# A change to a kernel

A Trainium2 kernel in Tile. Each change is traced through the code before it is run; then its result is given, and at the end why.

## The inputs

From the reference program:

~~~python
D_MODEL = 1024
BATCH = 1
SEQ = 1024
DEPTH = 1
HEAD_DIM = 64
N_FOX_HEADS = 8
N_SB_HEADS = 8
FOX_WIDTH = N_FOX_HEADS * HEAD_DIM
SB_WIDTH = N_SB_HEADS * HEAD_DIM
MIX_WIDTH = FOX_WIDTH + SB_WIDTH
IN_COLS = 3 * FOX_WIDTH + 3 * SB_WIDTH + N_FOX_HEADS
Q_BLOCK = 128
N_MEM = 256
N_MEM_HEADS = 4
MEM_HEAD_DIM = D_MODEL // N_MEM_HEADS
D_FF = ((8 * D_MODEL // 3 + 255) // 256) * 256
CONV_WIDTH = 3
EPS = 1e-6
kernel_name = "hybrid_fox_stickbreak_memxattn_convffn"
_drawn_inputs = setup_inputs
def setup_inputs(seed: int = 0) -> dict:
    key = jax.random.key(seed)
    ks = jax.random.split(key, 24)
    f32 = jnp.float32
    def nrm(k, shape, fan_in):
        return jax.random.normal(k, shape, f32) * (fan_in ** -0.5)
    def gain(k, shape):
        return 1.0 + 0.02 * jax.random.normal(k, shape, f32)
    return {
        "x": jax.random.normal(ks[0], (BATCH, SEQ, D_MODEL), f32),
        "mem": jax.random.normal(ks[1], (BATCH, N_MEM, D_MODEL), f32),
        "attn_norm_g": gain(ks[2], (DEPTH, D_MODEL)),
        "w_in": nrm(ks[3], (DEPTH, D_MODEL, IN_COLS), D_MODEL),
        "b_forget": jnp.linspace(1.0, 6.0, N_FOX_HEADS, dtype=f32)[None, :]
                    + 0.1 * jax.random.normal(ks[4], (DEPTH, N_FOX_HEADS), f32),
        "fox_out_g": gain(ks[5], (DEPTH, FOX_WIDTH)),
        "sb_out_g": gain(ks[6], (DEPTH, SB_WIDTH)),
        "w_out": nrm(ks[7], (DEPTH, MIX_WIDTH, D_MODEL), MIX_WIDTH),
        "xattn_norm_g": gain(ks[8], (DEPTH, D_MODEL)),
        "mem_norm_g": gain(ks[9], (DEPTH, D_MODEL)),
        "w_mq": nrm(ks[10], (DEPTH, D_MODEL, D_MODEL), D_MODEL),
        "w_mkv": nrm(ks[11], (DEPTH, D_MODEL, 2 * D_MODEL), D_MODEL),
        "w_mo": nrm(ks[12], (DEPTH, D_MODEL, D_MODEL), D_MODEL),
        "ffn_norm_g": gain(ks[13], (DEPTH, D_MODEL)),
        "w_up": nrm(ks[14], (DEPTH, D_MODEL, 2 * D_FF), D_MODEL),
        "conv_w": nrm(ks[15], (DEPTH, CONV_WIDTH, 2 * D_FF), CONV_WIDTH),
        "conv_b": 0.02 * jax.random.normal(ks[16], (DEPTH, 2 * D_FF), f32),
        "w_down": nrm(ks[17], (DEPTH, D_FF, D_MODEL), D_FF),
        "final_norm_g": gain(ks[18], (D_MODEL,)),
    }
def setup_inputs(seed=0):
    import zlib
    import numpy as np
    out = dict(_drawn_inputs(seed))
    spreads = {}
    factors = {'attn_norm_g': 2.669,
     'fox_out_g': 5.226,
     'sb_out_g': 5.088,
     'xattn_norm_g': 8.0,
     'mem_norm_g': 8.0,
     'ffn_norm_g': 4.772,
     'conv_b': 4.984,
     'final_norm_g': 2.903}
    for name, (base, spread) in spreads.items():
        noise = np.random.default_rng([zlib.crc32(name.encode()), seed]).standard_normal(out[name].shape)
        drawn = base * np.exp(spread * noise) if base else spread * noise
        out[name] = __import__('jax').numpy.asarray(drawn.astype(out[name].dtype))
    for name, factor in factors.items():
        out[name] = (out[name] * factor).astype(out[name].dtype)
    return out
~~~

## The kernel

This version passes the check below. Parts that the changes do not touch are left out, as marked.

~~~python
from bisect import insort
from contextlib import ExitStack
from heapq import heappop, heappush
import concourse.bass as bass
import concourse.tile as tile
from concourse import mybir
from concourse._compat import with_exitstack
from concourse.masks import make_identity
F32 = mybir.dt.float32
F32R = mybir.dt.float32r
BF16 = mybir.dt.bfloat16
AF = mybir.ActivationFunctionType
# ... lines 13 to 16 left out
P = 128
D = 1024
KC = D // P
S = 1024
TB = S // P
# ... lines 22 to 36 left out
class Step:
    def __init__(self, eng, length, f, after, take, give, at, late, lock, behind, seq):
        self.eng, self.length, self.f, self.after = eng, length, f, after
        self.take, self.give, self.at, self.late, self.lock, self.behind, self.seq = take, give, at, late, lock, behind, seq
        self.begin = self.end = None
class Plan:
    def __init__(self, bufs, ahead=None):
        self.bufs, self.steps, self.emitted, self.ahead = dict(bufs), [], 0, ahead
    def add(self, eng, length, f, after=(), take=(), give=(), at=0.0, late=200, lock=False,
            behind=None):
        s = Step(eng, length, f, list(after), list(take), list(give), at, late, lock, behind,
                 len(self.steps))
        self.steps.append(s)
        return s
# ... lines 51 to 60 left out
    def run(self):
        left = self.steps[self.emitted:]
        due = {e: [] for e in ("PE", "ACT", "DVE", "POOL", "DMA")}
        free, locked = dict.fromkeys(due, 0.0), dict.fromkeys(due, 0.0)
        followers, missing, order, ending = {}, {}, [], []
        for s in left:
            fore = [p for p in s.after if p.end is None]
# ... lines 68 to 73 left out
        while len(order) < len(left):
# ... lines 75 to 77 left out
            for eng, q in due.items():
                if free[eng] > now:
                    continue
                for n, (_, _, ready, s) in enumerate(q):
                    if ready > now or s.behind is not None and s.behind.begin is None:
# ... lines 83 to 89 left out
                    slow = s.lock and other and locked[other] > now
# ... lines 91 to 93 left out
                    if s.lock:
# ... lines 95 to 98 left out
                    heappush(events, s.end + s.late)
                    for f in followers.get(s.seq, ()):
                        missing[f.seq] -= 1
                        if not missing[f.seq]:
                            insort(due[f.eng], (f.at, f.seq, max(p.end + p.late * (self.ahead is None or p.eng != f.eng) for p in f.after), f))
# ... lines 104 to 114 left out
def hybrid_block(ctx, tc, x, mem, w, wf, pcol, bfg, fing, out):
    nc = tc.nc
    V, A, G, T = nc.vector, nc.scalar, nc.gpsimd, nc.tensor
# ... lines 118 to 147 left out
    def make_w(rp, wp):
        def get(i, eng=G, later=None):
            hi = wp.tile([P, 1024], F32R, tag="whi", name=f"whi{i}")
            lo = wp.tile([P, 1024], F32R, tag="wlo", name=f"wlo{i}")
            for c in (slice(0, 512), slice(512, 1024)):
                raw = rp.tile([P, 512], F32, tag="wraw", name=f"wraw{i}", bufs=3)
                in_turn("load", lambda: nc.sync.dma_start(raw, w[i, :, c]))
                if eng is A:
                    A.activation(hi[:, c], raw, AF.Copy)
                else:
                    in_turn("high", lambda: G.tensor_scalar(out=hi[:, c], in0=raw, scalar1=1.0, scalar2=0.0,
                                                            op0=ALU.mult, op1=ALU.add))
                def low(c=c, raw=raw):
                    in_turn("low", lambda: V.tensor_tensor(lo[:, c], raw, hi[:, c].bitcast(F32), op=ALU.subtract))
                if later is None:
                    low()
                else:
                    later.append(low)
            return hi, lo
# ... lines 167 to 171 left out
    def split(hi, lo, ps, scale):
        if isinstance(scale, float):
            A.activation(hi, ps, AF.Copy, scale=scale)
        else:
            A.activation(hi, ps, AF.Identity, scale=scale)
        V.scalar_tensor_tensor(out=lo, in0=ps, scalar=scale, in1=hi.bitcast(F32),
                               op0=ALU.mult, op1=ALU.subtract)
    def norm_half(src_tiles, gcol, hi, lo, pst, wk, n=4, tags=(("T", 2),), xtag="xn", eng=V, then=()):
# ... lines 180 to 190 left out
                G.tensor_scalar(out=t, in0=xs, scalar1=rs[:, j:j + 1], scalar2=0.0, op0=ALU.mult, op1=ALU.add)
            xn.append(t)
        if then:
            last_w["low"] = i_
        for f in then:
            f()
        for kc in range(KC):
            tg, nb = tags[kc % len(tags)]
            pt = pst.tile([P, 512], F32, tag=tg, name="ptn", bufs=nb)
            for j in range(n):
                T.transpose(pt[:, j * P:(j + 1) * P], xn[j][:, kc * P:(kc + 1) * P], ident)
            split(hi[kc], lo[kc], pt[:, :n * P], col(gcol + kc))
    ti = 0
    wp = ctx.enter_context(tc.tile_pool(name="wp", bufs=2, reuse_waits="tile"))
    getw = make_w(wp, wp)
    slot_pool = {}
    ta = ctx.enter_context(tc.tile_pool(name="ta", bufs=1, reuse_waits="tile"))
    pad = ctx.enter_context(tc.tile_pool(name="pad", bufs=1, side="right"))
    V.memset(pad.tile([P, 56], F32, name="pad"), 0.0)
    tb_ = ctx.enter_context(tc.tile_pool(name="tb", bufs=1, side="right", reuse_waits="tile"))
    sqp = ctx.enter_context(tc.tile_pool(name="sqp", bufs=1, reuse_waits="tile"))
    slot_pool.update({0: ta, 3: ta, 1: tb_, 2: tb_})
    def slot(k, nm, kc=KC, dt=F32R):
        t = slot_pool[k].tile([P, 4096], dt, tag=f"t{k}", name=nm)
        return t.rearrange("p (k c) -> p k c", k=kc)
    qkp = {"f": ctx.enter_context(tc.tile_pool(name="qkf", bufs=2, reuse_waits="tile"))}
    vp = ctx.enter_context(tc.tile_pool(name="vp", bufs=3, reuse_waits="tile"))
    def slot_list(k, nm, kc=KC):
        t = slot(k, nm, kc)
        return [t[:, i, :] for i in range(kc)]
    def half(k, l, nm):
        return slot_list(k, nm + "h"), slot_list(l, nm + "l")
    def eight(nm, n):
        t = [qkp["f"].tile([P, 1024], F32R, tag=g, name=f"{nm}_{g}{i}", bufs=b)
             for g, b, i in (("q", 2, 0), ("q", 2, 1), ("k1", 2, 0), ("k1", 2, 1), ("k20", 1, 0))]
        v5 = vp.tile([P, 2, 1024], F32R, tag="v", name=nm + "_v0")
        v7 = vp.tile([P, 2, 1024], F32R, tag="v", name=nm + "_v1")
        t += [v5[:, 0, :], v5[:, 1, :], v7[:, 0, :]]
        w_ = 4096 // n
        t = [x_[:, c:c + w_] for x_ in t for c in range(0, 1024, w_)]
        return t[:n], t[n:]
    att = ExitStack()
    ps = att.enter_context(tc.tile_pool(name="ps", bufs=2, space=PSUM, reuse_waits="tile"))
    first_w, later = [], []
    hT = [half(0, 1, "h1_0"), half(2, 3, "h1_1")]
    with tc.tile_pool(name="nx", bufs=4, side="right", reuse_waits="tile") as nx:
        for th in range(2):
            xt = []
            for j in range(4):
                t = nx.tile([P, D], F32, tag="xin", name="xin")
                nc.sync.dma_start(t, x[(4 * th + j) * P:(4 * th + j + 1) * P, :])
                xt.append(t)
                if th == 0 and j % 2 == 1:
                    first_w.append(getw(ti, later=later))
# ... lines 245 to 261 left out
    qkp["s"] = att.enter_context(tc.tile_pool(name="qks", bufs=2, reuse_waits="tile"))
    pp = att.enter_context(tc.tile_pool(name="pp", bufs=1, reuse_waits="tile"))
    sw = att.enter_context(tc.tile_pool(name="sw", bufs=2, reuse_waits="tile"))
    def forget():
        wfr = sw.tile([P, 512], F32, tag="ost", name="wfr")[:, :8 * KC].rearrange("p (k c) -> p k c", k=KC)
        wft = sw.tile([P, 512], F32R, tag="ost", name="wft")
        wfh, wfl = [wft[:, i * 8 * KC:(i + 1) * 8 * KC].rearrange("p (k c) -> p k c", k=KC) for i in range(2)]
        nc.scalar.dma_start(wfr, wf)
        A.activation(wfh, wfr, AF.Copy)
        V.tensor_tensor(wfl, wfr, wfh.bitcast(F32), op=ALU.subtract)
        fz = sw.tile([8, S], F32, tag="aw", name="fz")
        fe = sw.tile([8, S], F32, tag="aw", name="fe")
        fc = pp.tile([8, S], F32, tag="p7", name="fc")
        for th in range(2):
            pf = ps.tile([P, 512], F32, tag="P", name="pf")
            for kc in range(KC):
                mm3(pf[:8, :], (wfh[:, kc, :], wfl[:, kc, :]),
                    (hT[th][0][kc], hT[th][1][kc]), kc == 0, kc == KC - 1)
            A.activation(fz[:, th * 512:(th + 1) * 512], pf[:8, :], AF.Identity, bias=bf)
        A.activation(fe, fz, AF.Abs)
        A.activation(fe, fe, AF.Exp, scale=-1.0)
        A.activation(fe, fe, AF.Ln, bias=1.0)
        V.tensor_scalar(out=fz, in0=fz, scalar1=-1.0, scalar2=0.0, op0=ALU.mult, op1=ALU.max)
        V.tensor_tensor_scan(out=fc, data0=fz, data1=fe, initial=0.0, op0=ALU.add, op1=ALU.add)
        nc.sync.dma_start(negc_d, fc)
# ... lines 287 to 293 stand in the diff
    def act(n):
        return 45 + n * 0.93
# ... lines 296 to 301 stand in the diff
            t["raw"] = sw.tile([P, 1024], F32, tag="aw", name=f"wraw{i}")
            nc.sync.dma_start(t["raw"], w[i])
        l_ = plan.add(DMA, 1800, load, [d_ for grp in groups[-4:] for d_ in grp.done], ["aw"], at=at, late=1800)
        out_ = []
        for n in range(2):
            tag, bufs = ("tl", NL) if key[1] + n < 2 else ("ost", 2)
            def high(n=n):
                t["hi"].append(sw.tile([P, 512], F32R, tag="pth", name=f"whi{i}", bufs=NT))
                A.activation(t["hi"][n], t["raw"][:, n * 512:(n + 1) * 512], AF.Copy)
            def low(n=n, tag=tag, bufs=bufs):
                t["lo"].append(sw.tile([P, 512], F32R, tag="ptl" if tag == "tl" else tag, name=f"wlo{i}", bufs=bufs))
                V.tensor_tensor(t["lo"][n], t["raw"][:, n * 512:(n + 1) * 512], t["hi"][n].bitcast(F32), op=ALU.subtract)
            h_ = plan.add(ACT, act(512), high, [l_] + chain[3] + out_[-2:-1], ["th"], at=at)
            out_ += [h_, plan.add(DVE, dve(512), low, [h_], [tag], at=at, lock=True)]
        return out_
# ... lines 317 to 325 stand in the diff
                    t["hi"] = wp.tile([P, 1024], F32R, tag="whi", name=f"whi{i}")
                A.activation(t["hi"][:, c], t["raw", n], AF.Copy)
            def low(n=n, c=c):
                if n == 0:
                    t["lo"] = wp.tile([P, 1024], F32R, tag="wlo", name=f"wlo{i}")
# ... lines 331 to 340 stand in the diff
        return [weights[i][a].rearrange("p (k c) -> p k c", k=k) for a in ("hi", "lo")]
    vdone, qkdone, rowdone = {}, {}, {}
    line = []
    def proj_v(pr, wi, pace, ready=None):
        pvs = {}
        def products(tb, k, kc0):
            if k == 0 and kc0 == 0:
                pvs[tb] = ps.tile([P, 512], F32, tag="P", name="pv")
            th, o = tb // 4, (tb % 4) * P
            wt = parts(wi + k, 4)
            for kc in (4 * k + kc0, 4 * k + kc0 + 1):
                mm3(pvs[tb][:, :256], (hT[th][0][kc][:, o:o + P], hT[th][1][kc][:, o:o + P]),
                    [t[:, kc % 4, :] for t in wt], kc == 0, kc == KC - 1)
        def high(tb):
            if pr not in vts:
                vts[pr] = [vp.tile([P, TB, 2, 2 * HD], F32R, tag="v", name=f"v{pr}{a}") for a in range(2)]
            p4 = pvs[tb][:, :256].rearrange("p (h d) -> p h d", h=4)
            for a in range(2):
                A.activation(vts[pr][a][:, tb, :, :HD], p4[:, 2 * a:2 * a + 2, :], AF.Copy)
        def low(tb):
            p4 = pvs[tb][:, :256].rearrange("p (h d) -> p h d", h=4)
            for a in range(2):
                V.tensor_tensor(vts[pr][a][:, tb, :, HD:], p4[:, 2 * a:2 * a + 2, :],
                                vts[pr][a][:, tb, :, :HD].bitcast(F32), op=ALU.subtract)
        h_ = []
        for tbs in ((0, 1), (2,), (3,), (4,), (5,), (6, 7)):
            for k in range(2):
                for tb in tbs:
                    for kc0 in (0, 2):
                        at = pace(6 * mm(256))
                        last = k == 1 and tb == 7 and kc0 == 2
                        line.append(plan.add(PE, 6 * mm(256), lambda tb=tb, k=k, kc0=kc0: products(tb, k, kc0),
                                             line[-1:] + ready[k], ["P"] * (k == 0 and kc0 == 0),
                                             ["hi", "hi", "lo", "lo"] * last, at=at))
                    if k == 1:
                        x_ = plan.add(ACT, 2 * act(128), lambda tb=tb: high(tb), [line[-1]] + h_,
                                      ["v", "v"] * (tb == 0), at=at - E_LEAD)
                        h_ = [x_]
                        vdone[pr, tb] = plan.add(DVE, 2 * dve(128), lambda tb=tb: low(tb), [x_], [], ["P"], at=at - E_LEAD)
    def proj_qk(kind, pr, wi, pace, ready):
# ... lines 381 to 401 left out
        def low(which, th):
# ... lines 403 to 410 left out
        for which in range(2):
            for th in range(2):
                for kc in range(KC):
                    at = pace(3 * mm(512))
                    line.append(plan.add(PE, 3 * mm(512), lambda which=which, th=th, kc=kc: products(which, th, kc),
                                         line[-1:] + ready[which], ["P"] * (kc == 0),
                                         ["hi", "lo"] * (th == 1 and kc == KC - 1), at=at))
                qkdone[kind, pr, which, th, "read"] = line[-1]
                rows = [rowdone[kind, pr - 1, a, g] for a in range(2) for g in range(2)] if pr else []
                h_ = plan.add(ACT, (2 + 2 * which) * act(512), lambda which=which, th=th: high(which, th), [line[-1]] + rows,
                              at=at - E_LEAD)
                qkdone[kind, pr, which, th] = [plan.add(DVE, 2 * dve(512), lambda which=which, th=th: low(which, th),
                                                        [h_], [], ["P"], at=at - E_LEAD)]
    def proj_mem(wi, pace, ready):
        cell = {}
        def room():
            mk_ = slot(1, "mk")
            mT_ = slot(0, "mT")
            mk.extend([mk_[:, :, a * NMEM:(a + 1) * NMEM] for a in range(2)])
            cell["mT"] = [[mT_[:, kc, a * NMEM:(a + 1) * NMEM] for kc in range(KC)] for a in range(2)]
            nc.sync.dma_start(mT_.rearrange("p k c -> p (k c)").bitcast(F32), mT_d.bitcast(F32))
        moved = plan.add(DMA, 100, room, [qkdone["s", 3, 1, 0, "read"]], at=0, late=8000)
# ... lines 433 to 440 left out
        def vals(nh, kc, mb):
            mT = cell["mT"]
            if kc == 0 and mb == 0:
                if nh == 0:
                    mv_ = slot(2, "mv", 4)
                    mv.extend([mv_[:, 2 * a:2 * a + 2, :] for a in range(2)])
# ... lines 447 to 450 left out
        def hi_lo(o, src, n, at):
            h_ = plan.add(ACT, act(n), lambda: A.activation(o()[0], src(), AF.Copy), [line[-1]], at=at - E_LEAD)
            plan.add(DVE, dve(n), lambda: V.tensor_tensor(o()[1], src(), o()[0].bitcast(F32), op=ALU.subtract),
                     [h_], [], ["P"], at=at - E_LEAD)
        for c in range(KC):
            for kc0 in range(0, KC, 2):
                at = pace(6 * mm(256))
                line.append(plan.add(PE, 6 * mm(256), lambda c=c, kc0=kc0: keys(c, kc0),
                                     line[-1:] + ready[c] + [moved], ["P"] * (kc0 == 0), ["hi", "lo"] * (kc0 == 6),
                                     at=at))
            hi_lo(lambda c=c: (mk[0][:, c, :], mk[1][:, c, :]), lambda c=c: cell["pk", c][:, :NMEM], NMEM, at)
        for nh in range(2):
            for kc in range(KC):
                for mb in range(2):
                    at = pace(3 * mm(512))
                    line.append(plan.add(PE, 3 * mm(512), lambda nh=nh, kc=kc, mb=mb: vals(nh, kc, mb),
                                         line[-1:] + ready[KC + 4 * nh + kc // 2], ["P", "P"] * (kc == 0 and mb == 0),
                                         ["hi", "lo"] * (kc % 2 and mb), at=at))
# ... lines 469 to 472 left out
    negcs, kindend, before, stored, rms = {}, [], [None, None], {}, []
    class Group:
# ... lines 475 to 477 left out
        def scores(self):
            kind, pr, a, g = self.kind, self.pr, self.a, self.g
            self.done = []
            for j in range(4):
# ... lines 482 to 486 left out
                need = qkdone[kind, pr, 0, g] + sum([qkdone[kind, pr, 1, th] for th in range(g + 1)], [])
                ms = []
                for n, (c0, w_) in enumerate(ch):
                    ms.append(plan.add(PE, 2 * mm(w_), lambda i=i, c_=c_, n=n, c0=c0, w_=w_:
                                       self.score(i, c_, n, c0, w_), need + ms,
                                       ["S"] + [f"p{i}", "fx" if kind == "f" else "aw"] * (n == 0), at=at,
                                       behind=before[0]))
                    before[0] = ms[-1]
                self.last_score = ms[-1]
                if kind == "f":
                    prev = [plan.add(POOL, 250, lambda i=i, c_=c_: self.fox0(i, c_), [negcs[2 * pr + a]["in"]], ["nm"],
                                     at=at - R_STEP, lock=True, behind=before[1])]
                    before[1] = prev[0]
                    for n, (c0, w_) in enumerate(ch):
                        last = n == len(ch) - 1
                        prev = [plan.add(DVE, 100 + dve(w_) + 130 * last + 175 * (last and w_ > P),
                                         lambda i=i, c_=c_, n=n, c0=c0, w_=w_: self.fox1(i, c_, n, c0, w_),
                                         prev + [ms[n]], [],
                                         ["S"] + ["nm"] * last + ["negc"] * (i == 7 and last), at=at)]
# ... lines 506 to 508 left out
                    o_ = plan.add(POOL, 100 + n0 * 1.05, lambda i=i, c_=c_: self.fox3(i, c_), [r_], [], ["fx"], at=at, lock=True)
                    last = e_
                else:
# ... lines 512 to 520 left out
                    o_ = plan.add(POOL, 200 + n0 * 2.3, lambda i=i, c_=c_: self.sb4(i, c_), [s_] + pos, [], ["aw"], at=at,
                                  lock=True)
                    last = ng[-1]
                self.done.append(o_)
# ... lines 525 to 577 left out
        def values(self):
            kind, pr, a, g, m = self.kind, self.pr, self.a, self.g, self.m
            nkb = 4 * g + 4
            t_, h_, l_, o_ = chain
            for kb in range(nkb):
# ... lines 583 to 588 left out
                l_ = [plan.add(DVE, dve(n), lambda kb=kb, n=n: self.low(kb, n), h_ + l_, ["tl"], ["T"], at=at)]
                o_ = [plan.add(PE, 2 * mm(n), lambda kb=kb, n=n: self.apply(kb, n), l_ + o_ + [vdone[pr, kb]],
                               ["O"] * (kb == 0), ["th", "tl"] + ["v"] * (kb == 7 and a == 1), at=at)]
            chain[:] = t_, h_, l_, o_
            e_ = plan.add(ACT, act(512), self.end1, o_, ["ost"] * (a == 0), at=at)
# ... lines 594 to 599 left out
            if not keep:
                z_ = plan.add(DMA, 200, self.end5, [y_], at=at, late=2000)
                stored.setdefault(kind, []).append(z_)
                plan.add(DMA, 0, lambda: None, [z_], [], ["th", "tl"], at=at)
            q_ = plan.add(ACT, act(512), self.end6, [y_], [], ["ost"] * (pr == 0), at=at)
            if pr > 0:
                q_ = plan.add(POOL if pr < 3 else DVE, 1280 if pr < 3 else dve(512), self.end7, [q_], [], ["ost"], at=at,
                              lock=True)
# ... lines 608 to 617 left out
            t = self.sp["th", kb] = sw.tile([P, 512], F32R, tag="pth", name="pth", bufs=NT)
            A.activation(t[:, 512 - n:], self.sp["pt", kb][:, 512 - n:], AF.Copy)
        def low(self, kb, n):
# ... lines 621 to 669 left out
    rsg = [const.tile([P, TB], F32, name=f"rsg{s}") for s in range(2)]
# ... lines 671 to 680 left out
        rsqrt_mean(r, r, 4, 512)
    k2s = {k: [qkp[k].tile([P, S], F32R, tag=f"k2{a}", name=f"k2{k}{a}", bufs=1) for a in range(2)] for k in KINDS}
    for k in KINDS:
        for a in range(2):
            (G if k == "f" else V).memset(k2s[k][a][(1 - a) * HD:(2 - a) * HD, :].bitcast(F32), 0.0)
    sqacc = {"f": sw.tile([P, S], F32, name="sqaccf", bufs=1), "s": sqp.tile([P, S], F32, tag="sq", name="sqaccs")}
    vts, qks, osts, mk, mv = {}, {}, {}, [], []
    mixS = room = None
    MIXED = 40
    QK, VAL, TAIL, FOX, LAST = 21.8, 22.5, 1.6, 8.044, (11.147, 13.376)
    share = [QK + VAL] + [7.66, 7.66, 7.66, 7.66, 8.46, 8.46, 8.46, 8.46, 8.06, 8.06, 8.06, 8.06, 8.46, 8.46, 8.46, 8.46, 8.06, 8.06, 8.06, 8.06, 8.46, 8.46, 8.46, 8.46, 10.755, 10.755, 10.755, 10.755, 14.818, 14.818, 14.818, 14.818]
    share.append(1e3)
    spot = [0, 0.0]
    def pace(length):
        while spot[1] >= share[spot[0]] * 1e3:
            spot[1] -= share[spot[0]] * 1e3
            spot[0] += 1
        at = spot[0] - 1 + spot[1] / (share[spot[0]] * 1e3)
        spot[1] += length
        return at
    def mixed_first(wi, pace, ready):
        m, xs, x_, moved = {}, {}, {}, {}
        def room(th, k):
            t = slot(k, f"mxf{th}")
# ... lines 705 to 711 stand in the diff
                                          [r_] + stored["f"][th::2], at=0, late=2600) for a in range(2)]
        def load_x(nh, t2):
            rows = slice(t2 * 2 * P, (t2 + 1) * 2 * P)
            xs[nh, t2] = sw.tile([P, D], F32, tag="negc", name="xs", bufs=2).rearrange("p (b c) -> p b c", b=2)
            nc.sync.dma_start(xs[nh, t2], x[rows, nh * 512:(nh + 1) * 512].rearrange("(b p) c -> p b c", p=P))
        def store_x(nh, t2):
            rows = slice(t2 * 2 * P, (t2 + 1) * 2 * P)
            nc.sync.dma_start(x1_d[rows, nh * 512:(nh + 1) * 512].rearrange("(b p) c -> p b c", p=P), xs[nh, t2])
        def products(key, nh, tb, kc):
            if kc == 0:
                xs["pm", nh, tb] = ps.tile([P, 512], F32, tag="P", name="pm")
            wt = weights[key]
            wt = [wt[a][kc % 2] if isinstance(wt[a], list) else wt[a][:, kc % 2 * 512:(kc % 2 + 1) * 512]
                  for a in ("hi", "lo")]
            c = slice(tb % 4 * P, (tb % 4 + 1) * P)
            mm3(xs["pm", nh, tb], [t[:, kc, c] for t in m[tb // 4]], wt, kc == 0, kc == 3)
        def add_x(nh, tb):
            t = xs[nh, tb // 2][:, tb % 2, :]
            V.scalar_tensor_tensor(out=t, in0=xs["pm", nh, tb], scalar=rsg[0][:, tb:tb + 1], in1=t,
                                   op0=ALU.mult, op1=ALU.add)
        keys = [wi + i for i in range(4)]
        for th, nh in ((0, 0), (0, 1), (1, 1), (1, 0)):
            kept = (th, nh) == (0, 1)
            if (th, nh) == (1, 0):
                at = spot[0] - 1 + spot[1] / (share[spot[0]] * 1e3) - W_LEAD - 1
                keys[:2] = [("late", i) for i in range(2)]
                ready[:2] = [prep_late(wi + i, at, keys[i]) for i in range(2)]
            b0 = 4 * th
            for tbs in ((b0, b0 + 1), (b0 + 2, b0 + 3)):
                for tb in tbs:
                    if tb % 2 == 0:
                        x_[nh, tb // 2] = plan.add(DMA, 900, lambda nh=nh, tb=tb: load_x(nh, tb // 2), [], ["negc"],
                                                   at=spot[0] - 2, late=2600)
                for kc, tb in [(2 * k + i, tb) for k in range(2) for tb in tbs for i in range(2)]:
# ... lines 746 to 748 left out
                    line.append(plan.add(PE, 3 * mm(512), lambda key=key, nh=nh, tb=tb, kc=kc: products(key, nh, tb, kc),
                                         line[-1:] + ready[2 * nh + kc // 2] + moved[th, kc], ["P"] * (kc == 0),
                                         ["hi", "lo"] * last, at=at))
                    if kc < 3:
                        continue
                    e_ = plan.add(DVE, dve(512), lambda nh=nh, tb=tb: add_x(nh, tb), [line[-1], x_[nh, tb // 2]] + rms[th:th + 1],
                                  [], ["P"], at=at - E_LEAD)
                    if tb % 2 == 1:
                        z_ = plan.add(DMA, 100, lambda nh=nh, tb=tb: store_x(nh, tb // 2), [e_], at=at, late=2000)
                        plan.add(DMA, 0, lambda: None, [z_], [], ["negc"], at=at)
    def load_negc(h, at):
        t = negcs[h] = {}
        def f():
            t["t"] = sw.tile([P, S], F32, tag="negc", name="negc", bufs=2)
            nc.sync.dma_start(t["t"], negc_d[h:h + 1, :].broadcast_to([P, S]))
        t["in"] = plan.add(DMA, 100, f, [], ["negc"], at=at, late=2600 if h else 9000)
# ... lines 765 to 774 left out
    for i in range(2):
        weights[i] = dict(zip(("hi", "lo"), first_w[i]))
    proj_v(0, 0, pace, [[], []])
    w0 = ready(2)
    mark = len(plan.steps)
    proj_qk("f", 0, 2, pace, w0)
    plan.emit((mark + len(plan.steps)) // 2)
    forget()
    plan.emit()
    for pr in range(4):
        for n, kind in enumerate(KINDS):
            if kind == "s":
                proj_qk("s", pr, wi, pace, ready(2))
            for grp in groups[8 * pr + 4 * n:8 * pr + 4 * n + 4]:
                if kind == "f" and grp.g == 0:
                    load_negc(2 * pr + grp.a, grp.m - 1.5)
                last = grp.scores()
            kindend.append(last)
            if pr == 3 and kind == "s":
                room = plan.add(DMA, 0, mixed_room, [rowdone["f", 3, a, 1] for a in range(2)], ["v", "v"], at=28)
                for kc in range(3):
                    for a in range(2):
                        plan.add(DMA, 1800, lambda a=a, kc=kc: nc.sync.dma_start(
                            mixS[a][kc].bitcast(F32), mix_d[a][4 + kc].bitcast(F32)), [room] + stored["s"], at=MIXED)
            for grp in groups[8 * pr + 4 * n:8 * pr + 4 * n + 4]:
                grp.values()
        if pr < 3:
# ... lines 802 to 807 stand in the diff
    order = plan.run()
    ordered = True
    with tc.manual_schedule(engines={ENG.PE, ENG.DVE, ENG.Activation, ENG.Pool, ENG.SP}):
        for f in order:
            f()
    ordered = False
    ti = 44
    def mixed_out(m, nh, evac):
        nonlocal ti
        wt2 = [[t.rearrange("p (k c) -> p k c", k=2) for t in getw(ti + a)] for a in range(2)]
        ti += 2
        for tbs in ((0, 1), (2,), (3,), (4,), (5,), (6, 7)):
            pm = {tb: ps.tile([P, 512], F32, tag="P", name="pm") for tb in tbs}
            for k in range(2):
                wt = wt2[k]
                for tb in tbs:
                    for kc in (2 * k, 2 * k + 1):
                        mm3(pm[tb], (m[0][kc][:, tb * P:(tb + 1) * P], m[1][kc][:, tb * P:(tb + 1) * P]),
                            (wt[0][:, kc % 2, :], wt[1][:, kc % 2, :]), kc == 0, kc == 3)
                    if k == 1:
                        evac(tb, slice(nh * 512, (nh + 1) * 512), pm[tb])
    att.close()
    cwp = ctx.enter_context(tc.tile_pool(name="cwp", bufs=1))
    cw = cwp.tile([P, 192], F32, name="cw")
# ... lines 832 to 835 left out
    xr = [x1p.tile([P, D], F32, tag=f"xr{tb}", name=f"xr{tb}") for tb in range(TB)]
    mid = ExitStack()
    wk = mid.enter_context(tc.tile_pool(name="wk", bufs=7, reuse_waits="tile"))
    ps = mid.enter_context(tc.tile_pool(name="ps2", bufs=3, space=PSUM, reuse_waits="tile"))
    wrk = mid.enter_context(tc.tile_pool(name="wrk", bufs=1, reuse_waits="tile"))
    waiting = []
# ... lines 842 to 860 left out
    for th in range(2):
# ... lines 862 to 873 left out
                pq = ps.tile([P, 512], F32, tag="P", name="pqm", bufs=3)
# ... lines 875 to 912 left out
        po = ps.tile([P, 512], F32, tag="P", name="pom", bufs=3)
# ... lines 914 to 916 left out
    add, sub = ALU.add, ALU.subtract
# ... lines 918 to 921 left out
    omw = [slot(k, f"om0{n_}").rearrange("p k c -> p (k c)") for k, n_ in ((3, "h"), (0, "l"))]
# ... lines 923 to 935 left out
    mid_plan = Plan({"P": 3, "S": 3, "T": 2, "hi": 0, "lo": 0, "raw": 3, "xn": 3, "m0": 1, "m1": 1}, AHEAD)
    on = mid_plan.add
    MM, ROUND, LOW, SUM, STORE, ADD = 3 * 232, act(512), dve(512), 1300, 700, 6000
# ... lines 939 to 950 left out
    def values_steps():
        cell, evs, chain_ = {}, [], []
        for h in range(4):
            need = []
            for mb in range(2):
# ... lines 956 to 960 left out
                def low(h=h, mb=mb):
                    V.tensor_tensor(cell["hl", h, mb][1], cell["pt", mb], cell["hl", h, mb][0].bitcast(F32), op=sub)
                at = 4 * h + 0.5 * mb
                chain_ = [on(PE, 436, turn, chain_, ["T"], ["xn"] * mb, at=at, late=200)]
                h_ = on(ACT, ROUND, high, chain_, [f"m{mb}"], at=at)
                l_ = on(DVE, LOW, low, [h_], [], ["T"], at=at)
                need += [h_, l_]
            for cc in range(2):
# ... lines 969 to 987 left out
                made[("s3", "s4")[q], f] = on(DVE, LOW, plus_low, [h_], at=at + 3, lock=True)
# ... lines 989 to 993 left out
    def accumulate(name, dst, src, after, at):
        accs[name] = on(POOL, STORE, lambda: onto_a(dst, src), after, at=at, late=ADD)
        return accs[name]
    wmo_steps = []
    def weight_steps(i):
        out_ = []
        for n, c in enumerate((lo_, hi_)):
            def load(n=n, c=c):
                wmo[i, "raw", n] = wp.tile([P, 512], F32, tag="wraw", name=f"wraw{to + i}", bufs=3)
                nc.sync.dma_start(wmo[i, "raw", n], w[to + i, :, c])
            def high(n=n, c=c):
                if n == 0:
                    wmo[i] = [wp.tile([P, 1024], F32R, tag="whi", name=f"whi{to + i}")]
                A.activation(wmo[i][0][:, c], wmo[i, "raw", n], AF.Copy)
            def low(n=n, c=c):
                if n == 0:
                    wmo[i].append(wp.tile([P, 1024], F32R, tag="wlo", name=f"wlo{to + i}"))
                V.tensor_tensor(wmo[i][1][:, c], wmo[i, "raw", n], wmo[i][0][:, c].bitcast(F32), op=sub)
            b_ = wmo_steps[-1:] or [[None] * 3]
            at = 6
            l_ = on(DMA, 100, load, [], ["raw"], at=at, late=2600, behind=b_[0][0])
            h_ = on(ACT, ROUND, high, [l_], ["hi"] * (n == 0), at=at, behind=b_[0][1])
            o_ = on(DVE, LOW, low, [h_], ["lo"] * (n == 0), ["raw"], at=at, lock=True, behind=b_[0][2])
            wmo_steps.append([l_, h_, o_])
            out_ += [h_, o_]
# ... lines 1019 to 1021 left out
    for s in range(2):
        for j in range(4):
            for k in range(2):
# ... lines 1025 to 1033 left out
                chain_ = [on(PE, 2 * MM, prod, chain_ + ready_mo[2 * s + k], ["S"] * (k == 0),
                             ["hi", "lo"] * (j == 3), at=at)]
# ... lines 1036 to 1039 left out
            after = chain_
            if s == 0:
                u_steps.append(on(ACT, ROUND, evac_u, chain_, at=at))
                after = u_steps[-1:]
                u_steps[-1].give.append("S")
                accumulate(("u", j), xr[j][:, hi_], u[j], after, 45)
            else:
                lo_steps.append(on(DVE, LOW, evac_lo, after, [], ["S"], at=at))
                accumulate(("ul", j), xr[j][:, lo_], u[j], lo_steps[-1:], 40)
    wr = slot(1, "mow", dt=F32).rearrange("p k c -> p (k c)")
# ... lines 1050 to 1052 left out
    loads = [on(DMA, 100, lambda t=t, i=i: nc.sync.dma_start(t, w[to + i]), at=8 + n / 10, late=9000 + 2300 * n)
# ... lines 1054 to 1057 left out
    t1s = [on(DVE, LOW, tt(V, b11[f], b12[f], b11[f], sub), [loads[f // 2], loads[2 + f // 2]], at=24 + f, lock=True)
           for f in range(4)]
    t3s = [on(DVE, LOW, tt(V, b12[f], b12[f], b22[f], sub), [loads[4 + f // 2], t1s[f]], at=22 + 2.7 * f, lock=True)
           for f in range(4)]
    split_steps = {}
    def mo_steps(k, va, vb, na, nb, tags, at0):
        banks_, chain_ = {}, []
        for f in range(4):
            o = {}
            pool, tg = (wk, ("xn", "xn")) if f % 2 else (wp, ("whi", "wlo"))
            take = ("xn", "xn") if f % 2 else ("hi", "lo")
            need = []
            at = at0 + 2.8 * f
            for m, (v, n_) in enumerate(((va, na), (vb, nb))):
# ... lines 1072 to 1074 left out
                def low(m=m, v=v, f=f, o=o):
                    V.tensor_tensor(o[m][1], v[f], o[m][0].bitcast(F32), op=sub)
                h_ = on(ACT, ROUND, high, n_[f], [take[m]], at=at - 2)
                l_ = on(DVE, LOW, low, [h_], at=at - 2, lock=True)
                split_steps.setdefault((k, m), []).append(l_)
                need += [h_, l_]
# ... lines 1081 to 1092 left out
    finals = {(j, c): [] for j in range(TB) for c in range(2)}
    def outs(k, j, tag, *parts_, after=()):
        last = [split_steps[k, "out"][j], *after]
# ... lines 1096 to 1104 left out
    u7 = [outs(7, j, "PSTP"[j], ([], add_to(u[j], o7, j)), after=[accs["u", j], accs["ul", j]])[0] for j in range(4)]
# ... lines 1106 to 1110 left out
    for j in range(4):
        def copy(j=j):
            A.activation(a22n12[j], o5[j], AF.Copy)
        c_ = on(ACT, ROUND, copy, [split_steps[5, "out"][j]] + [accs["s4x", i] for i in range(2)], at=outs_at)
        outs(5, j, "STPS"[j], ([(j, 1)], add_to(xr[j][:, hi_], o5, j)), after=[c_])
        finals[4 + j, 1].append(accumulate(("p5", j), xr[4 + j][:, hi_], a22n12[j], [c_], 58))
    for a in range(2):
        for i in range(2):
            accumulate(("s2", a, i), s1t[i], om_pair(a, 0, i),
                       split_steps[5, 0][2 * i:2 * i + 2] + ([accs["s2", 0, i]] if a else []), 50 + a)
    t2s = [on(DVE, LOW, tt(V, b11[f], b22[f], b11[f], sub), [split_steps[5, 1][f]], at=58 + f, lock=True) for f in range(4)]
    t4s = [on(DVE, LOW, tt(V, b21[f], b21[f], b11[f], sub), [loads[6 + f // 2], t2s[f]], at=58 + f, lock=True)
           for f in range(4)]
    o3 = mo_steps(3, s3, b22, each([accs["s4x", i] for i in range(2)], 2), [[loads[4 + f // 2]] for f in range(4)], "PSPS", 53)
    outs_at = 64.5
    for j in range(4):
        outs(3, j, "PSPS"[j], ([(j, 1)], add_to(xr[j][:, hi_], o3, j, sub, True)))
    o6 = mo_steps(6, s1, b11, each([accs["s2", 1, i] for i in range(2)], 2), [[t_] for t_ in t2s], "PSPS", 64)
    outs_at = 75.5
    for j in range(4):
        l_ = outs(6, j, "PSPS"[j], ([(j, 1)], add_to(xr[j][:, hi_], o6, j)), ([], add_to(u[j], o6, j)), after=[u7[j]])
        for n, c in ((1, hi_), (0, lo_)):
            finals[4 + j, n].append(accumulate(("v", j, c.start), xr[4 + j][:, c], u[j], l_, 74))
    o4 = mo_steps(4, a22, b21, [[made["a22", 0, f]] for f in range(4)], [[t_] for t_ in t4s], "PSPS", 75)
    outs_at = 86
    for j in range(4):
        outs(4, j, "PSPS"[j], ([(4 + j, 0)], add_to(xr[4 + j][:, lo_], o4, j)))
        finals[j, 1].append(accs["u", j])
        finals[j, 0].append(accs["ul", j])
    ti = to + 8
    def views(t, n):
        return [t[:, i * 512:(i + 1) * 512] for i in range(n)]
    def retile(k, nm, dt=F32):
        return x1p.tile([P, D], dt, tag=f"xr{k}", name=nm)
    tiles = {}
    def lazy(name, make):
        if name not in tiles:
            tiles[name] = make()
        return tiles[name]
    def b_views(q):
        return lazy(("b", q), lambda: views(slot((3, 0)[q], ("b11", "b21")[q]).rearrange("p k c -> p (k c)"), 8))
    free_b22 = split_steps[3, 1] + t2s
    def xn_tile(th, j):
        if th and j > 1:
            return lazy("xv", lambda: vp.tile([P, 2, D], F32, tag="v", name="xnv"))[:, j - 2, :]
        return wk.tile([P, D], F32, tag="xn", name="xn")
    ssr = [[small.tile([P, 4], F32, tag=g, bufs=2, name=g) for g in ("ss", "rs")] for _ in range(2)]
    xns, spills = {}, {}
    def norm_steps(th, at):
        out_ = []
        ss, rs = ssr[th]
        for j in range(4):
            row = 4 * th + j
            def square(c, j=j, row=row):
                A.activation(b22[j], xr[row][:, (lo_, hi_)[c]], AF.Square, scale=D ** -0.5, accum_out=(ss, rs)[c][:, j:j + 1])
            def mean(j=j):
                V.tensor_scalar(out=ss[:, j:j + 1], in0=ss[:, j:j + 1], scalar1=rs[:, j:j + 1], scalar2=EPS,
                                op0=add, op1=add)
            def power(j=j):
# ... lines 1170 to 1179 left out
            spills[row] = on(DMA, 100, lambda row=row: nc.sync.dma_start(x2_d[row * P:(row + 1) * P, :], xr[row]),
                             finals[row, 0] + finals[row, 1], at=at + j, late=3500)
# ... lines 1182 to 1189 left out
    for kc in range(KC):
# ... lines 1191 to 1193 left out
        def plain(kc=kc, cell=cell):
            f1[kc] = views(lazy(("f1", kc // 2), lambda: retile(kc // 2, f"f1{kc // 2}")), 2)[kc % 2]
# ... lines 1196 to 1198 left out
        def low(kc=kc, cell=cell):
# ... lines 1200 to 1202 left out
        at = 80 + 0.5 * kc
        t_ = on(PE, 436, turn, norm0, ["T"], ["xn"] * 4 * (kc == KC - 1), at=at)
        free = [accs["s2", a, i] for a in range(2) for i in range(2)] + [made["s4", f] for f in range(4)]
        h_ = on(ACT, 45 + ROUND, high, [t_] + free, at=at)
        l_ = on(DVE, 650, low, [h_], at=at)
        f_steps[kc] = on(ACT, 45 + ROUND, plain, [t_, l_, spills[kc // 2]], [], ["T"], at=at)
        b_steps[kc] = [h_, l_]
    ops = [{}, {}]
    tmp = []
    def op_tile(e, o):
        def make():
            if o in ("a11", "a12"):
                return pairs(wp.tile([P, 1024], F32R, tag="whi" if o == "a11" else "wlo", name=f"{o}{e}"))
            if e == 0 and o != "s4":
                t = lazy("ops0", lambda: slot(1, "ops").rearrange("p k c -> p (k c)"))
# ... lines 1218 to 1229 left out
    def load_gate(n):
        t = retile((2 * n) % 3, f"wg{n}")
        nc.sync.dma_start(t, w[up0 + 2 * n])
        raws[n] = views(t, 2)
    def load_val(n):
        t = retile((2 * n + 1) % 3, f"wv{n}")
        nc.sync.dma_start(t, w[up0 + 2 * n + 1])
        raws[n] = raws[n] + views(t, 2)
# ... lines 1238 to 1278 left out
    def load_steps(n, after, takes, at):
        i = up0 + 2 * n
        def gate():
            wraws[n, 0] = views(sqp.tile([P, 1024], F32, tag="sq", name="raw_g"), 2) if n == 0 else tmp[:2]
            for k in range(2):
                nc.sync.dma_start(wraws[n, 0][k], w[i, :, k * 512:(k + 1) * 512])
        def val():
            if n == 0:
                wraws[n, 1] = [wrk.tile([P, 512], F32, tag=g, name="raw_" + g) for g in ("pth1", "ptl1")]
            else:
                wraws[n, 1] = views(wk.tile([P, D], F32, tag="xn", name="raw_v1"), 2)
            for k in range(2):
                nc.sync.dma_start(wraws[n, 1][k], w[i + 1, :, k * 512:(k + 1) * 512])
        return [on(DMA, 200, f_, a_, t_, at=at_, late=3500)
                for f_, a_, t_, at_ in zip((gate, val), after, takes, at)]
    def high_low(n, o, src, after, at, eng, take=()):
# ... lines 1295 to 1299 left out
        h_ = on(eng, ROUND if eng == ACT else 640, high, after, take, at=at, lock=eng == POOL)
        l_ = on(DVE, LOW, lambda: V.tensor_tensor(ops[n][o][1], src(), ops[n][o][0].bitcast(F32), op=sub), [h_],
                at=at, lock=True)
        op_steps[n, o] = [h_, l_]
        return [h_, l_]
    def gate_steps(n, g_, after, at):
        for k, o in enumerate(("a11", "a12")):
            high_low(n, o, lambda k=k: wraws[n, 0][k], [g_] + after, at + k, POOL, [("hi", "lo")[k]])
    def sum_steps(n, g_, v_, at, free, take):
        def total(dst, a, b, op, after, at):
            return [on(POOL, SUM, lambda: G.tensor_tensor(dst(), a(), b(), op=op), after, at=at, lock=True)]
# ... lines 1311 to 1323 left out
    mo_raw = [q_ for l_ in wmo_steps for q_ in l_]
    g0, v0 = load_steps(0, ([evs[7]], [evs[7]]), (["m0"], ["m1"]), (60, 61))
    tmps = on(DMA, 0, lambda: tmp.extend(wp.tile([P, 512], F32, tag="wraw", name=f"tmp{i}", bufs=3) for i in range(3)),
              mo_raw, ["raw"] * 3, at=60, late=0)
# ... lines 1328 to 1332 left out
    def rest(i):
        if i < 10:
            g, b = (("q", 2), ("q", 2), ("k1", 2), ("k1", 2), ("k20", 1))[i // 2]
            return lazy(("rest", i // 2), lambda: views(qkp["f"].tile([P, 1024], F32R, tag=g, name=f"bt_{g}", bufs=b), 2))[i % 2]
        n = (i - 10) // 4
        return lazy(("restv", n), lambda: views(vp.tile([P, 2, 1024], F32R, tag="v", name=f"bt_v{n}")
                                                .rearrange("p k c -> p (k c)"), 4))[(i - 10) % 4]
    def t_view(q, i):
        if q == "t1":
            return lazy("t1", lambda: views(slot(2, "t1").rearrange("p k c -> p (k c)"), 8))[i]
        if q == "t2":
            return lazy("t2", lambda: sum([views(qmp.tile([P, 2, 512], F32R, tag=f"qm{a}", name=f"t2{a}{n}")
# ... lines 1345 to 1347 left out
        return rest(n) if n < 22 else lazy("t4x", lambda: views(wk.tile([P, D], F32R, tag="xn", name="t4x"), 2))[n - 22]
    def t_plain(q, k):
        if q == "t1":
            return views(lazy(("t1", k // 2), lambda: retile(4 + k // 2, f"t1f{k // 2}")), 2)[k % 2]
        return views(lazy(("t2", k // 2), lambda: retile(6, "t2f0") if k < 2 else
                          wk.tile([P, D], F32, tag="xn", name="t2f1")), 2)[k % 2]
    def t_split(q, k, src, after, at, take=()):
        def high():
            A.activation(t_view(q, k), src(), AF.Copy)
        def low():
            V.tensor_tensor(t_view(q, 4 + k), src(), t_view(q, k).bitcast(F32), op=sub)
        h_ = on(ACT, ROUND, high, after, take, at=at)
        t_steps[q, k] = [h_, on(DVE, LOW, low, [h_], at=at, lock=True)]
# ... lines 1361 to 1371 left out
    for k in range(4):
# ... lines 1373 to 1379 left out
        def low(k=k):
# ... lines 1381 to 1384 left out
        h_ = on(ACT, 45 + ROUND, high, [x_] + kept, at=92 + k)
        t_steps["b22", k] = [h_, on(DVE, 650, low, [h_, y_], [], ["T"], at=92.5 + k)]
        t_steps["t2f", k] = y_
        t_split("t2", k, lambda k=k: t_plain("t2", k), [y_] + split_steps[4, 1] + split_steps[3, 1], 93 + k)
        if k % 2:
            for q in range(2):
                def onto_f1(q=q, i=k // 2):
                    onto_a(tiles["f1", 2 * q + i], tiles["t2", i])
                accs["t", q, k // 2] = on(POOL, STORE, onto_f1, [t_steps["t2f", k - 1], y_] + [f_steps[4 * q + k - 1], f_steps[4 * q + k]],
                                          at=93 + k - 10, late=ADD)
# ... lines 1395 to 1398 left out
    on(DMA, 0, lambda: None, [accs["t", q, 1] for q in range(2)] + t_steps["t2", 2] + t_steps["t2", 3], [], ["xn"], at=90, late=0)
# ... lines 1400 to 1423 left out
    for k, op, q, tag, at in (("p5", "s1", "t1", "P", 96), ("p6", "s2", "t2", "S", 99), ("p3", "s4", "b22", "T", 102),
                              ("p7", "s3", "t3", "P", 105), ("p4", "a22", "t4", "S", 108)):
# ... lines 1426 to 1431 left out
    t1, t2, b22, t3, t4 = [[t_view(q, i) for i in range(8)] for q in ("t1", "t2", "b22", "t3", "t4")]
# ... lines 1433 to 1481 left out
    for k in (1, 3, 0):
        t = slot(k, f"dn{k}", dt=F32).rearrange("p k c -> p (k c)")
# ... lines 1484 to 1486 left out
    t = slot(2, "dn2", dt=F32).rearrange("p k c -> p (k c)")
# ... lines 1488 to 1500 left out
    hv = [h_ for t in vq + qq for h_ in views(t, 2)]
    B22, A22 = hv[:H], hv[H:]
    with ExitStack() as behind:
        for l_ in first_loads[:2 * 8]:
            behind.enter_context(tc.issue_after(l_.ins))
# ... lines 1506 to 1511 left out
    res = [h_ for t in res for h_ in views(t, 2)]
# ... lines 1513 to 1525 left out
    def op_tile(nm):
        tag = ("whi" if nm == "a" else "wlo") if step % 2 == 0 else "xn"
        pool = wp if step % 2 == 0 else wk
        return pairs(pool.tile([P, 1024], F32R, tag=tag, name=f"op{nm}"))
    def dn_product(fa, fb, held=0, done=None, ready=None, in_order=False):
# ... lines 1531 to 1536 left out
        for f in range(H):
            oa, ob = op_tile("a"), op_tile("b")
            step += 1
            for dst, src in ((oa, fa), (ob, fb)):
                with ExitStack() as behind:
                    for ins in queue:
                        behind.enter_context(tc.issue_after(ins))
                    low = split_op(dst, src(f), A)
                if in_order:
                    queue[:] = last_round[0], low
# ... lines 1547 to 1562 left out
    with ExitStack() as behind:
        for l_ in second_loads[:22]:
            behind.enter_context(tc.issue_after(l_.ins))
# ... lines 1566 to 1570 left out
    tq = [wp.tile([P, 512], F32, tag="wraw", name=f"tq{i}", bufs=3) for i in range(3)]
# ... lines 1572 to 1597 left out
    rows = [None] * TB
# ... lines 1599 to 1678 left out
def kernel(**inputs):
# ... lines 1680 to 1687 left out
    for name, a in laid.items():
        a = _np.ascontiguousarray(a)
        arrays[f"in_{name}_dram"] = a
        args.append(nc.dram_tensor(f"in_{name}_dram", a.shape, _mybir.dt.from_np(a.dtype), kind="ExternalInput").ap())
    args.append(nc.dram_tensor("out_0_dram", (S, D), _mybir.dt.float32, kind="ExternalOutput").ap())
# ... lines 1693 to 1696 left out
~~~

## The check

Each version is built for the chip and then run in the instruction-level simulator with its race detector on. The run must end, and the outputs must be finite and agree with the reference within bounds. A version can fail by a data race, a semaphore race, a deadlock, NaN or inf, wrong values, a read of memory that it has not written, or a refusal by the build. The simulator fills memory that was never written with NaN and refuses most reads of bytes that still belong to an earlier tile. Tile gives a tile its slot at its first write; tiles of one tag take their slots in the order in which the code first writes them, while other ready work may be reordered; a deadlock over slots is found when the kernel is built.

## Change 1, to the kernel above

~~~diff
--- before.py
+++ after.py
@@ -287,7 +287,7 @@
     NT, NL = 4, 3
     R_STEP, T_OFF, T_LEN, W_LEAD, E_LEAD = 0.296, 0.698, 0.645, 1.126, 0.136
     plan = Plan({"P": 2, "S": 3, "T": 2, "O": 1, "th": NT, "tl": NL, "aw": 2, "ost": 2, "fx": 4, "raw": 3, "nm": 2,
-                 "hi": 0, "lo": 0, "negc": 2, "v": 3} | {f"p{i}": 1 for i in range(TB)})
+                 "hi": 0, "lo": 0, "rx": 0, "negc": 2, "v": 3} | {f"p{i}": 1 for i in range(TB)})
     PE, ACT, DVE, POOL, DMA = "PE", "ACT", "DVE", "POOL", "DMA"
     def mm(n):
         return max(120, 40 + n * 0.39)
@@ -296,6 +296,7 @@
     def dve(n):
         return 75 + n * 1.07
     weights, prepared, chain = {}, [], [[], [], [], []]
+    RX, rx, rx_end = range(26, 40), [], []
     def prep_late(i, at, key):
         t = weights[key] = {"hi": [], "lo": []}
         def load():
@@ -317,9 +318,13 @@
     def prep(i, at):
         t = weights[i] = {}
         out_ = []
+        raw = "rx" if i in RX else "raw"
         for n, c in enumerate((slice(0, 512), slice(512, 1024))):
             def load(n=n, c=c):
-                t["raw", n] = wp.tile([P, 512], F32, tag="wraw", name=f"wraw{i}", bufs=3)
+                if raw == "rx":
+                    t["raw", n] = rx[(2 * i + n) % 8]
+                else:
+                    t["raw", n] = wp.tile([P, 512], F32, tag="wraw", name=f"wraw{i}", bufs=3)
                 in_turn("load", lambda: nc.sync.dma_start(t["raw", n], w[i, :, c]))
             def high(n=n, c=c):
                 if n == 0:
@@ -331,10 +336,12 @@
                 in_turn("low", lambda: V.tensor_tensor(t["lo"][:, c], t["raw", n], t["hi"][:, c].bitcast(F32),
                                                        op=ALU.subtract))
             b_ = prepared[-1:] or [[None] * 3]
-            l_ = plan.add(DMA, 900, load, [], ["raw"], at=at, late=1800, behind=b_[0][0])
+            l_ = plan.add(DMA, 900, load, [], [raw], at=at, late=1800, behind=b_[0][0])
             h_ = plan.add(ACT, act(512), high, [l_], ["hi"] * (n == 0), at=at, behind=b_[0][1])
-            o_ = plan.add(DVE, dve(512), low, [h_], ["lo"] * (n == 0), ["raw"], at=at, lock=True, behind=b_[0][2])
+            o_ = plan.add(DVE, dve(512), low, [h_], ["lo"] * (n == 0), [raw], at=at, lock=True, behind=b_[0][2])
             prepared.append([l_, h_, o_])
+            if raw == "rx":
+                rx_end[:] = [o_]
             out_ += [h_, o_]
         return out_
     def parts(i, k):
@@ -705,7 +712,7 @@
             m[th] = [t[:, 4 * a:4 * a + 4, :] for a in range(2)]
         def load(th, a, kc):
             nc.sync.dma_start(m[th][a][:, kc, :].bitcast(F32), mix_d[a][kc][:, th * 512:(th + 1) * 512].bitcast(F32))
-        for th, k, after in ((0, 3, [qkdone["s", 3, 1, 1, "read"]]), (1, 0, line[-1:])):
+        for th, k, after in ((0, 3, rx_end), (1, 0, line[-1:])):
             r_ = plan.add(DMA, 0, lambda th=th, k=k: room(th, k), after, at=0, late=500)
             for kc in range(4):
                 moved[th, kc] = [plan.add(DMA, 900, lambda th=th, a=a, kc=kc: load(th, a, kc),
@@ -802,6 +809,7 @@
             proj_qk("f", pr + 1, wi, pace, ready(2))
             proj_v(pr + 1, wi, pace, ready(2))
         else:
+            plan.add(DMA, 0, lambda: rx.extend(slot(3, "rx", 8, F32)[:, i, :] for i in range(8)), [qkdone["s", 3, 1, 1, "read"]], [], ["rx"] * 8, at=0)
             room.after.append(proj_mem(wi, pace, ready(16)))
             mixed_first(wi, pace, ready(4))
     ENG = mybir.EngineType
~~~

### Trace

1. The diff, in order.
 - `plan` gains a count `"rx": 0`. It is a planner counter only.
 - `RX, rx, rx_end = range(26, 40), [], []` adds three names.
 - `prep` picks `raw = "rx"` for i in 26..39. Its load then writes `rx[(2 * i + n) % 8]` instead of a new `wraw` tile of pool `wp`.
 - `prep`'s load takes `[raw]`, its low step gives `[raw]`, and `rx_end[:] = [o_]` keeps the last low step.
 - `mixed_first` has `room(0, 3)` follow `rx_end` instead of the last read of s3.
 - The `else` branch for `pr == 3` adds a DMA step of length 0. It fills `rx` from `slot(3, "rx", 8, F32)` (pool `ta`, tag `t3`, bufs=1) and gives `["rx"] * 8`.

2. Which weights fall in `RX`? Pair 0 uses v 0,1 and f 2,3 and s 4,5. Each later pair uses six more (f, v, s), so s3 uses 22,23. Then `ready(16)` covers 24..39 and `ready(4)` covers 40..43. The later `ti = 44` agrees. `RX` is therefore the memory projection's weights except the first two: 14 weights, 28 half loads. The body of `ready` is left out, but these counts fix its numbering.

3. Indices. With n = 0, 1: i=26 gives 52%8=4 and 5; i=27 gives 6, 7; i=28 gives 0, 1; i=29 gives 2, 3; i=30 gives 4, 5 again. In the middle, i=34 gives 4, 5. At the end i=38 gives 4, 5 and i=39 gives 6, 7. Each index stays within 0..7. Entry 4 serves i=26, 30, 34 and 38; entry 5 serves the same weights' second halves; entries 0..3 serve 28/29, 32/33 and 36/37; entries 6, 7 serve 27, 31, 35 and 39.

4. Is `raw` bound correctly in the closure `load`? `raw` is a local of each `prep` call and is never reassigned in it, so a deferred `load` sees its own weight's value. The dictionary keys `t["raw", n]` are unaffected. This closes.

5. Is `rx` filled before its first use? The count starts at 0 and only the new step gives 8. A load for i=26 takes one, so it is planned after the fill. The fill follows `qkdone["s", 3, 1, 1, "read"]`, and that key exists because `proj_qk("s", 3, ...)` ran earlier in the same `pr` trip. No planner cycle arises: s3 needs weights 22 and 23, which use `raw`, and loads 24 and 25 also use `raw`. The loads are chained by `behind`, so weight 40 comes after 39, which only delays it.

6. Is `rx_end` bound in time? `plan.add` does `list(after)`, a copy made when `mixed_first` adds the room step. `ready(16)` is evaluated as an argument before `proj_mem` and therefore before `mixed_first`, so `rx_end` should hold the second low step of i=39. The earlier lows begin before it through `behind`, and each low follows its high and its load. Hence every use through `rx` is emitted before `slot(3, "mxf0")` is created. As an ordering of emission this closes.

7. What did slot 3 hold before? `hT[1]` is `half(2, 3, ...)`, so slot 3 is the low part of the second half. Its last printed readers are the s3 products with th=1. The fill follows the last of those, so the reuse of that tile is timely.

8. Shape. `slot` makes `[P, 4096]` and views it as `p (k c)` with k=8, so c=512. `[:, i, :]` is `[P, 512]`, which fits `w[i, :, c]` and the `t["hi"][:, c]` halves. ACT reading F32 SBUF and DVE reading two SBUF operands that start at partition 0 are legal. No pool grows if the tag stays `t3`: 4096 F32 has the same 16 KiB per partition as the F32R tile.

9. How many tiles does the fill create? The line is
 `rx.extend(slot(3, "rx", 8, F32)[:, i, :] for i in range(8))`.
 In a generator expression only the iterable of the first `for`, here `range(8)`, is evaluated once. The element expression `slot(3, "rx", 8, F32)[:, i, :]` is evaluated on every trip. `slot` is
 `t = slot_pool[k].tile([P, 4096], dt, tag=f"t{k}", name=nm)`
 and keeps no cache; `lazy`, which shares some tiles elsewhere, is absent here. So eight calls make eight distinct tiles, T0..T7, all of tag `t3` in pool `ta`, and `rx[i]` is columns 512·i.. of Ti.

10. Does one slot suffice for T0..T7? `ta` is opened with `bufs=1`, so only one `t3` tile can hold memory at a time. The uses, in the order of `in_turn("load", ...)` and `behind`, are:
 - i=26 n=0: the SP DMA writes T4. T4 takes the slot once `hT[1]`'s low tile is done.
 - i=26 n=1: the SP DMA writes T5 for the first time. It needs the slot that T4 holds.
 - T4 is released after all its accessors, and these include the load, high and low of i=30, 34 and 38 (n=0).
 - The load of i=30 n=0 comes later on the same SP queue than T5's first write, because the loads are kept in turn.

11. Can the scheduler get past this by moving T4's later loads ahead? The kernel runs under `tc.manual_schedule` with SP among the engines, so the emitted order stands. Even with reordering, i=38's load into T4 overwrites what i=34's high and low must read. Those write `whi`/`wlo` tiles with bufs=2, whose slots free only after PE has consumed the weights in sequence, starting with 26 and its second half from T5. T5's data cannot arrive, so PE cannot consume weight 26. The cycle holds through that path too: T5's first write → T4's release → T4's use at i=38 → PE's use of earlier weights → weight 26's second half → T5's first write.

12. Might the failure instead be a race or stale data, with T5 simply placed over T4? T4 and T5 are separate tiles and the use is at disjoint columns, so the intended bytes would not overlap. A slot, however, is given per tile and is freed only on release of the earlier one. The planner's counter `rx` of 8 knows nothing of this and does not prevent it. The wait on the slot is therefore never met, and a cycle over slots is found at build time.

13. Remaining place: `slot(3, "mxf0")` would be a ninth tile of this tag, behind the same cycle. It adds nothing earlier. The weights 40..43 return to `wraw` with three buffers and their usual gives, which closes.

14. Weighing. Indices, planner counts, closure binding, shapes and the ordering of `mxf0` all hold. The one fault is certain on every schedule: eight `t3` tiles with interleaved lifetimes against one buffer, first met at the load of weight 26's second half. The forecast is a slot deadlock found at build.

Verdict before the run: it deadlocks (chance of passing: 4 in 100).

### Result

The version deadlocked.

~~~text
DeadlockException: Deadlock detected!
Tile rx_6264 (needed by I-6282, InstDMACopy from kernel.py::328) is waiting for a slot of tag 't3' of pool 'ta' (bufs=1); all of that tag's slots are held by rx_6263.
Tile pk_6404 (needed by I-6405, InstMatmult from kernel.py::169) is waiting for a slot of tag 'P' of pool 'ps' (bufs=2); all of that tag's slots are held by pk_6268, pk_6343.
If the tiles on a line above must be live at the same time, raise bufs= for their tag or give some of them another tag.
  line 1701, in kernel: with _tile.TileContext(nc, schedule_with_timeline_sim=True) as tc:
~~~

## Trying a fix

Step 9 found it, with steps 10 and 11: the generator calls `slot` eight times. `rx_6264`, wanted by DMA `I-6282`, waits for the single `t3` slot of `ta` that `rx_6263` holds. The line on `pk_6404` follows. One shared tile is needed.

~~~diff
--- before.py
+++ after.py
@@ -810,5 +810,5 @@
             proj_v(pr + 1, wi, pace, ready(2))
         else:
-            plan.add(DMA, 0, lambda: rx.extend(slot(3, "rx", 8, F32)[:, i, :] for i in range(8)), [qkdone["s", 3, 1, 1, "read"]], [], ["rx"] * 8, at=0)
+            plan.add(DMA, 0, lambda: rx.extend(t[:, i, :] for t in [slot(3, "rx", 8, F32)] for i in range(8)), [qkdone["s", 3, 1, 1, "read"]], [], ["rx"] * 8, at=0)
             room.after.append(proj_mem(wi, pace, ready(16)))
             mixed_first(wi, pace, ready(4))
~~~

`slot` now runs once, in the outermost iterable, so all eight entries are columns of one `t3` tile that follows the low part of `hT[1]`. Each reload waits for the high and low steps that read its columns, and `mxf0` follows `rx_end`. Space is unchanged. The remaining risk is a second slot cycle in the new plan, in `wp`, `ps` or at `mxf0`, that the first one hid; the printed counts show none. Chance of passing: 88 in 100.

The patched version passed the check.

The run confirms that one `t3` tile ends the deadlock and that the rest of change 1 holds in the simulator; the patched version was not run on a chip. The patch cures the fault for the check and gives up neither an overlap nor a part of the change. Both waits are gone, which fits the reading of the `P` wait as a consequence. A `dt` argument on `slot_list` would be another place to mend.

## Why change 1 failed

One slot cannot serve tiles whose uses interleave in an order that the scheduler cannot change, as under `tc.manual_schedule` here: a slot goes to a tile at its first write and passes on only after the last use of the tile that holds it. The `bufs=1` of `ta` and the build's report of a slot wait carry this. Before the change each half load made its own `wraw` tile, and three buffers of `wp` passed on in load order.

On a chip. The build stops while the instructions are being ordered, so no program exists and nothing reaches a chip.

The trace in hindsight. The forecast was right. Steps 9 and 10 decided it: one `slot` call per trip, then entry 5's first write held behind entry 4's release.

Step 13 is false in "would be a ninth tile of this tag": the low part of `hT[1]` also has tag `t3`, so with eight `rx` tiles `mxf0` is the tenth.

Steps 2, 5 and 6 rest in part on the left-out body of `ready`. The result settles step 12's doubt, since the build reported a slot wait. The failure did not test step 6's ordering of `mxf0` behind the last `rx` use; the patched version ran with it and passed. Step 14 names no second fault, and the patched version met none.

To carry over. When a change shares one tile as several slices through a comprehension or generator, check whether the allocating call is evaluated on every trip, as it is in the element expression or in the iterable of an inner `for`, and if so count the tiles it makes against the tag's `bufs` and their interleaved uses.
